# A change to a kernel

A Trainium2 kernel in raw Bass. Each change is traced through the code before it is run; then its result is given, and at the end why.

## The inputs

From the reference program:

~~~python
D_MODEL = 1024
BATCH = 1
SEQ = 512
DEPTH = 1
DEC_BATCH = 8
DEC_SEQ = 1
PAST_LEN = 4096
PAGE_SIZE = 128
D_RNN = D_MODEL
RG_BLOCKS = 16
RG_BW = D_RNN // RG_BLOCKS
CONV_W = 4
RG_C = 8.0
GLA_HEADS = 4
GLA_DK = D_MODEL // 2
GLA_DV = D_MODEL
GLA_DKH = GLA_DK // GLA_HEADS
GLA_DVH = GLA_DV // GLA_HEADS
GLA_RANK = 16
GLA_TAU = 16.0
GLA_CHUNK = 64
N_GROUPS = 4
EXP_PER_GROUP = 8
N_EXPERTS = N_GROUPS * EXP_PER_GROUP
D_EXPERT = 512
TOP_K = 2
MOE_BLOCK = 128
ALPHA = (2.0 * DEPTH) ** 0.25
BETA = (8.0 * DEPTH) ** -0.25
LN_EPS = 1e-5
RMS_EPS = 1e-6
N_IN = 2 * D_RNN + 2 * GLA_DK + 2 * GLA_DV + GLA_RANK + 2 * D_MODEL
kernel_name = 'hawk_gla_hiermoe_deepnorm_adaln_step'
F32 = jnp.float32
~~~

The reference program's inputs, by name, type and shape:

~~~text
x_prompt: float32 [1, 512, 1024]
x_sample: float32 [8, 1, 1024]
state_conv: float32 [1, 8, 3, 1024]
state_rglru: float32 [1, 8, 1024]
state_gla: float32 [1, 8, 4, 128, 256]
c_prompt: float32 [1, 1024]
c_sample: float32 [8, 1024]
w_mod: float32 [1, 1024, 6144]
b_mod: float32 [1, 6144]
w_in: float32 [1, 1024, 7184]
b_in: float32 [1, 7184]
conv_w: float32 [1, 4, 1024]
conv_b: float32 [1, 1024]
rg_wa: float32 [1, 16, 64, 64]
rg_ba: float32 [1, 1024]
rg_wx: float32 [1, 16, 64, 64]
rg_bx: float32 [1, 1024]
rg_lambda: float32 [1, 1024]
gla_wa2: float32 [1, 16, 512]
gla_ba: float32 [1, 512]
gla_norm_g: float32 [1, 256]
p_a: float32 [1, 1024, 1024]
p_b: float32 [1, 1024, 1024]
w_o: float32 [1, 1024, 1024]
ln1_g: float32 [1, 1024]
ln1_b: float32 [1, 1024]
w_grp: float32 [1, 1024, 4]
b_grp: float32 [1, 4]
w_exp: float32 [1, 1024, 32]
b_exp: float32 [1, 32]
we_gate: float32 [1, 32, 1024, 512]
we_up: float32 [1, 32, 1024, 512]
we_down: float32 [1, 32, 512, 1024]
ln2_g: float32 [1, 1024]
ln2_b: float32 [1, 1024]
~~~

## The kernel

This version passes the check below. Parts that the changes do not touch are left out, as marked.

~~~python
from contextlib import ExitStack
import concourse.bass as bass
from concourse import mybir
F32 = mybir.dt.float32
I32 = mybir.dt.int32
ACT = mybir.ActivationFunctionType
ALU = mybir.AluOpType
AX = mybir.AxisListType.X
P = 128
D = 1024
KD = D // P
T = 512
NS = 8
NT = T + NS
HALF = NT // 2
TILES = 5
ORDER = (4, 0, 1, 2, 3)
CONV = 4
HEADS = 4
DKH = 128
DVH = 256
CH = 64
NCH = T // CH
RANK = 16
TAU = 16.0
NG = 4
EPG = 8
NE = NG * EPG
DE = 512
CAP = 64
PAIRS = 2 * NT
NBLK = 48
TW = NBLK + 2
SPLITS = 9
OOB = 1 << 20
ALPHA = 2.0 ** 0.25
LN_EPS = 1e-5
RMS_EPS = 1e-6
BIG = 1e30
WT = KD * 512
R_C = 0
R_CONVST = 9
R_H0 = 33
R_CONVW = 41
R_CONVB = 45
R_BA = 46
R_BX = 47
R_LAM = 48
R_BIN = 49
R_MISC = 56
ROWS = 57
EARLY_MOD = 4
LATE_MOD = {("rx", 1): 4, ("rx", 3): 5, ("ry", 1): 6, ("ry", 3): 7, ("rx", 5): 8, ("rx", 7): 9, ("ry", 5): 10, ("ry", 7): 11}
def plan_jobs():
    jobs = [("pack", 0), ("xt", 0), ("xt", 1)]
    for m in range(3):
        jobs += [("mod", m), ("xt", m + 2)]
    jobs += [("mod", 3), ("modT", 0)]
    for g in range(2):
        for c in range(4 * g, 4 * g + 4):
            jobs.append(("rx", c))
            if c % 2:
                jobs.append(("mod", LATE_MOD[("rx", c)]))
        for c in range(4 * g, 4 * g + 4):
            jobs += [("ry", c), ("ra", c), ("ri", c)]
            if c % 2:
                jobs.append(("mod", LATE_MOD[("ry", c)]))
    jobs += [("qk", c) for c in range(8)] + [("al", 0)] + [("la", c) for c in range(HEADS)]
    for c in range(8):
        jobs.append(("v", c))
        if c:
            jobs.append(("vt", c - 1))
    jobs.append(("vt", 7))
    jobs += [("kt", i) for i in range(4)]
    for n in range(NCH):
        jobs += [("ds", n), ("gg", n), ("os", n)]
    for c in range(4):
        jobs += [("ga", c), ("ss", c)]
    jobs += [("pa", c) for c in range(4)]
    for a, b, g in (("ga", "pa", 1), ("gb", "pb", 0), ("gb", "pb", 1)):
        jobs += [(a, c) for c in range(4 * g, 4 * g + 4)] + [(b, c) for c in range(4 * g, 4 * g + 4)]
    jobs += [("rlT", 0), ("hlT", 0)]
    for p in range(TILES):
        jobs.append(("wo", ORDER[p]))
        if p >= 1:
            jobs += [("ht", ORDER[p - 1]), ("lg", ORDER[p - 1])]
    jobs += [("ht", ORDER[4]), ("lg", ORDER[4]), ("rk", 0), ("plan", 0), ("table", 0)]
    return jobs
JOBS = plan_jobs()
INDEX = {job: n for n, job in enumerate(JOBS)}
WTILES = ([("w_mod", m * 512) for m in range(EARLY_MOD)]
          + [("w_in", c) for c in (0, 1024, 512, 1536, 2048, 2560, 3072, 3584, 4096, 4608)]
          + [("w_in", 5136), ("p_a", 0), ("w_in", 5136 + 512), ("p_a", 512)]
          + [("w_in", 6160), ("p_b", 0), ("w_in", 6160 + 512), ("p_b", 512)]
          + [("w_o", 0), ("w_o", 512)])
MOD_TILES = EARLY_MOD
def ring_slot(t):
    if t == len(WTILES) - 1:
        return 2
    return t % 3 if t < MOD_TILES else (t + 1) % 2
def ring_plan():
    last, turns, plan = {}, {}, []
    for t in range(len(WTILES)):
        s = ring_slot(t)
        turns[s] = turns.get(s, 0) + 1
        plan.append((s, last.get(s), turns[s]))
        last[s] = t
    return plan
RING = ring_plan()
def build(nc, t, outs):
    (y_prompt, y_sample, new_conv_p, new_rg_p, new_gla_p, new_conv_s, new_rg_s, new_gla_s) = outs
    hf_dram = nc.dram_tensor("hf_scratch", (NT, D), F32, kind="Internal").ap()
    mod_dram = nc.dram_tensor("mod_scratch", (9, 6 * D), F32, kind="Internal").ap()
    vs_dram = nc.dram_tensor("v_scratch", (NS, D), F32, kind="Internal").ap()
    pair_dram = nc.dram_tensor("pair_scratch", (PAIRS, D), F32, kind="Internal").ap()
    with ExitStack() as ctx:
        def sem(name):
            return ctx.enter_context(nc.semaphore(name))
        MEM = 53100
        mem = ctx.enter_context(nc.sbuf_tensor("mem", [P, MEM], F32))
        ps = ctx.enter_context(nc.psum_tensor("ps", [P, 8, 512], F32))
        def area(at, *shape):
            n = 1
            for s in shape:
                n *= s
            v = mem[:, at:at + n]
            if len(shape) == 2:
                v = v.rearrange("p (a b) -> p a b", b=shape[1])
            if len(shape) == 3:
                v = v.rearrange("p (a b c) -> p a b c", b=shape[1], c=shape[2])
            return v
        ring = [area(s * WT, KD, 512) for s in range(6)]
        B = 3 * WT
        hT = area(B, KD, NT)
        O = area(B + 4160, KD, NT)
        TB = B + 8320
        xn = [area(TB + 1024 * j, D) for j in range(2)]
        packrows = area(TB + 2048, D)
        v_tok = area(2 * WT, 4, D)
        bd = [area(2 * WT + 1024 * j, KD, P) for j in range(2)]
        x_tok = area(6 * WT, TILES, D)
        mod_sb = area(6 * WT + 5120, 6 * D)
        G = area(6 * WT + 5120, KD, NT)
        A0 = 6 * WT + 5120 + 6144
        A = area(A0, KD, NT)
        Q = area(A0 + 4160, KD, NT)
        mod_w = area(A0 + 4160, KD, 512)
        Z0 = A0 + 8320
        Z = area(Z0, KD, NT)
        L = area(Z0, HEADS, NT)
        K2 = area(Z0 + 2080, HEADS, NT)
        EX = area(TB, HEADS, NT)
# ... lines 153 to 157 left out
        S = [area(Z0, HEADS, DVH), area(Z0 + 1040, HEADS, DVH)]
# ... lines 159 to 179 left out
        def keep(*shape):
            n = 1
            for s in shape:
                n *= s
            v = area(small[0], *shape)
            small[0] += n
            assert small[0] <= MEM, small[0]
            return v
        ident = keep(P)
        ones = keep(P)
# ... lines 190 to 216 left out
        def rtmp(*shape):
            n = 1
            for s in shape:
                n *= s
            v = area(rt[0], *shape)
            rt[0] += n
            assert rt[0] <= TB + 3968
            return v
        LG = rtmp(TILES, NG + NE)
# ... lines 226 to 233 left out
        OH = rtmp(TILES, 2, NE)
        M = rtmp(TILES, NE)
        rank = rtmp(TILES, NE)
        before = rtmp(TILES + 1, NE)
        cnt = rtmp(5, NE)
        hits = rtmp(NE)
        plan_f = rtmp(5)
        plan_i = rtmp(6).bitcast(I32)
        row = rtmp(2)
# ... lines 243 to 252 left out
        blk_f = rtmp(NBLK)
        iota_i = rtmp(64)
        plan = area(Z0 + 3720, 5 * NBLK + 4).bitcast(I32)
        BLK_SLOT, BLK_IN0, BLK_IN1, LD_EXPERT, LD_AFTER = (k * NBLK for k in range(5))
        N_BLK, N_LD, N_EVEN, N_ODD = (5 * NBLK + k for k in range(4))
# ... lines 258 to 260 left out
        idx = area(Z0 + 3584, TW, 2).bitcast(I32)
# ... lines 262 to 337 left out
        plan_ready = sem("plan_ready")
        named_ready = sem("named_ready")
        idx_ready = sem("idx_ready")
        blocks_ready = sem("blocks_ready")
# ... lines 342 to 367 left out
        STARTS_AT_ONE = [s for l in (xt_done, xT_ready, act_ready, tr_done, acT_ready, y_ready)
                         for s in l]
        def rows(i):
            return P if i < 4 else NS
        def slot_banks(job):
            s = 2 * (INDEX[job] % 3)
            return ps[:, s:s + 2, :]
        def two_halves(job):
            return slot_banks(job)[:, :, 0:HALF]
        def halves(v):
            return v.rearrange("p (h n) -> p h n", h=2)
        def await_job(eng, job):
            eng.wait_ge(job_done, INDEX[job] + 1)
        def freed(job):
            return slot_free[INDEX[job] % 3]
        block = ctx.enter_context(nc.Block())
        @block.sync
        def _(sp):
            sp.dma_start(x_tok[0:NS, 4, :], t["x_sample"].rearrange("b o d -> (b o) d")).then_inc(x_in, 16)
            sp.dma_start(x_tok[:, 0:4, :], t["x_prompt"][0].rearrange("(i p) d -> p i d", p=P)).then_inc(x_in, 16)
            def load_tile(n):
                name, col = WTILES[n]
                s, before, _ = RING[n]
                if before is not None:
                    sp.wait_ge(w_used, before + 1)
                sp.dma_start(ring[s], t[name][0][:, col:col + 512].rearrange("(k p) n -> p k n", p=P))\
                  .then_inc(w_in_slot[s], 16)
            def load_late_mod(m):
                if m > EARLY_MOD:
                    sp.wait_ge(job_done, INDEX[("mod", m - 1)] + 1)
                sp.dma_start(mod_w[:], t["w_mod"][0][:, m * 512:(m + 1) * 512].rearrange("(k p) n -> p k n", p=P))\
                  .then_inc(mod_w_in, 16)
# ... lines 400 to 410 left out
            def load_state(b):
                if b >= 2:
                    sp.wait_ge(st_out[b % 2], 16 * (b // 2))
                    sp.wait_ge(job_done, INDEX[("os", b - 2)] + 1)
                else:
                    sp.wait_ge(job_done, INDEX[("kt", 3)] + 1)
                    sp.wait_ge(kt_ready, 1)
                sp.dma_start(st[b % 2], t["state_gla"][0, b].rearrange("h k v -> k h v")).then_inc(st_in[b % 2], 16)
# ... lines 419 to 427 left out
            def load_v(b):
                sp.dma_start(vb.rearrange("p h w -> p (h w)"), vs_dram[b:b + 1, :].to_broadcast([P, D])).then_inc(vb_in, 16)
# ... lines 430 to 463 left out
            def load_expert(slot, m, e):
                w = t[("we_gate", "we_up", "we_down")[m]][0, bass.ds(e, 1) if not isinstance(e, int) else slice(e, e + 1)]
                to = ring[3 * slot + m]
                if m < 2:
                    sp.dma_start(to, w.rearrange("o (p k) n -> p (o k) n", p=P)).then_inc(we_in[3 * slot + m], 16)
                else:
                    sp.dma_start(to.rearrange("p k n -> p (k n)"), w.rearrange("o (p k) n -> p (o k n)", p=P))\
                      .then_inc(we_in[3 * slot + m], 16)
            def store_hf(p):
                i = ORDER[p]
                sp.wait_ge(hf_ready, p + 1)
                sp.dma_start(hf_dram[i * P:i * P + rows(i), :], hf[p % 2][0:rows(i), :]).then_inc(hf_out[p % 2], 16)
            for p in range(4):
                store_hf(p)
            sp.wait_ge(job_done, INDEX[("wo", ORDER[4])] + 1)
            load_expert(0, 0, 0)
            load_expert(0, 1, 0)
            load_expert(0, 2, 0)
            load_expert(1, 0, 1)
            store_hf(4)
            sp.wait_ge(job_done, INDEX[("lg", ORDER[4])] + 1)
            load_expert(1, 1, 1)
            sp.wait_ge(idx_ready, 1)
            for j in range(2):
                sp.wait_ge(xg_in[j], 16)
            load_expert(1, 2, 1)
            sp.wait_ge(blocks_ready, 1)
            sp.wait_ge(started, 1)
            n = sp.value_load(plan[0:1, N_LD:N_LD + 1], min_val=0, max_val=NE)
            with sp.Fori(1, NE // 2) as i:
                for j in range(2):
                    with sp.If(n > i * 2 + j):
                        e = sp.value_load(plan[0:1, bass.ds(i * 2 + (j + LD_EXPERT), 1)], min_val=0, max_val=NE - 1)
                        after = sp.value_load(plan[0:1, bass.ds(i * 2 + (j + LD_AFTER), 1)], min_val=0, max_val=NBLK)
                        for m in range(3):
                            if m != 1:
                                sp.wait_ge(gu_done if m == 0 else dn_done, after + 2)
                                sp.sem_inc(sp_turns, 1)
                            sp.wait_ge(we_in[3 * j + m], i * 16 + 16 * j)
                            load_expert(j, m, e)
            for j, at in ((0, N_EVEN), (1, N_ODD)):
                m = sp.value_load(plan[0:1, at:at + 1], min_val=0, max_val=NBLK // 2)
                sp.wait_ge(moved[j], m * 16 + 16)
                sp.sem_inc(sp_turns, 1)
            for i in ORDER:
                r = rows(i)
                sp.dma_start(yp[i][0:r], pair_dram[2 * P * i:2 * P * i + 2 * r, :].rearrange("(p k) d -> p k d", k=2))\
                  .then_inc(yp_in[i], 16)
            for p, i in enumerate(ORDER):
                sp.wait_ge(y_out_ready, p + 1)
                r = rows(i)
# ... lines 515 to 521 left out
        def _(pool):
            steps = [0]
            def link(ins):
                steps[0] += 1
                ins.then_inc(pool_step, 1)
                pool.wait_ge(pool_step, steps[0])
            link(pool.memset(packrows[0:ROWS, :], 0.0))
            pool.sem_inc(rows_clear, 1)
            link(pool.memset(ident[:], 0.0))
            link(pool.memset(ones[:], 1.0))
            link(pool.memset(maskT[:], 1.0))
            link(pool.affine_select(out=ident[:], in_=ident[:], compare_op=ALU.not_equal, fill=1.0, base=0,
                               pattern=[[-1, P]], channel_multiplier=1))
            link(pool.affine_select(out=upper[:], in_=ones[:], compare_op=ALU.is_ge, fill=0.0, base=-1,
                               pattern=[[1, P]], channel_multiplier=-1))
            link(pool.affine_select(out=sel8[0:9, :], in_=ones[0:9, :], compare_op=ALU.is_ge, fill=0.0, base=-8,
                               pattern=[[0, P]], channel_multiplier=1))
            for q in range(2):
# ... lines 540 to 585 left out
            for j in range(2):
                link(pool.memset(xg[j][0:CAP, :], 0.0))
            pool.wait_ge(idx_ready, 1)
            for j in range(2):
                pool.wait_ge(hf_out[j], 16 * (3 - j))
            def gather(j):
                pool.sem_inc(pool_turns, 1)
                pool.indirect_dma_start(xg[j][0:CAP, :], None, hf_dram,
                                        bass.IndirectOffsetOnAxis(ap=gidx[j][0:CAP, 0:1], axis=0),
                                        bounds_check=NT - 1, oob_is_err=False).then_inc(xg_in[j], 16)
            for j in range(2):
                pool.tensor_copy(gidx[j][0:CAP, :], idx[0:CAP, j, 0:1]).then_inc(gidx_copied, 1)
                pool.wait_ge(gidx_copied, j + 1)
                gather(j)
            pool.wait_ge(blocks_ready, 1)
            n = pool.value_load(plan[0:1, N_BLK:N_BLK + 1], min_val=0, max_val=NBLK)
            def column(b, c):
                return idx[0:CAP, bass.ds(b, 1), c:c + 1].rearrange("p o c -> p (o c)")
            def scatter(i, j):
                pool.wait_ge(moved[j], i * 16 + 16)
                pool.tensor_copy(sidx[j][0:CAP, :], column(i * 2 + j, 1)).then_inc(sidx_copied, 1)
                pool.wait_ge(sidx_copied, i * 2 + (j + 1))
                pool.wait_ge(y_ready[j], i * 2 + 3)
                pool.sem_inc(pool_turns, 1)
                pool.indirect_dma_start(
                    pair_dram, bass.IndirectOffsetOnAxis(ap=sidx[j][0:CAP, 0:1], axis=0),
                    yb[j][0:CAP, :], None, bounds_check=PAIRS - 1, oob_is_err=False).then_inc(moved[j], 16)
# ... lines 613 to 636 left out
        def _(sc):
            steps = [0]
            def link(ins):
                steps[0] += 1
                ins.then_inc(act_step, 1)
                sc.wait_ge(act_step, steps[0])
# ... lines 643 to 661 left out
            def root_x(i):
                sc.wait_ge(rstd_q, i + 1)
                sc.activation(mv[0:rows(i), 2:3], mv[0:rows(i), 1:2], ACT.Sqrt).then_inc(rstd_a, 1)
# ... lines 665 to 670 left out
            def copy_mod(m):
                await_job(sc, ("mod", m))
                for g in range(4):
                    ins = sc.activation(mod_sb[0:9, m * 512 + g * P:m * 512 + (g + 1) * P],
                                        slot_banks(("mod", m))[32 * g:32 * g + 9, 0, 0:P], ACT.Copy)
                    if g < 3:
                        ins.then_inc(mod_ready, 1)
                    else:
                        link(ins)
                sc.sem_inc(mod_ready, 1)
                sc.sem_inc(freed(("mod", m)), 1)
# ... lines 682 to 699 left out
            sc.activation(lam[:, 3, :], lam[:, 2, :], ACT.Ln, bias=1.0).then_inc(lam_a, 1)
            def evacuate(job, out, func, bias, ready, half_view=True):
                await_job(sc, job)
                src = two_halves(job)
                sc.activation(halves(out), src, func, bias=bias).then_inc(freed(job), 1)
                return ready
            def sqrt_step(c):
                sc.wait_ge(th_ready, c + 1)
                sc.activation(rg["sq"][c % 2], rg["th"][c % 2], ACT.Sqrt).then_inc(sqrt_ready, 1)
# ... lines 709 to 758 left out
            def copy_v(c):
                await_job(sc, ("v", c))
                if c >= 2:
                    await_job(sc, ("vt", c - 2))
                link(sc.activation(halves(vf[c % 2]), two_halves(("v", c)), ACT.Identity,
                                   bias=fp[:, c, R_BIN + 3:R_BIN + 4]))
                sc.sem_inc(freed(("v", c)), 1)
                sc.sem_inc(vf_ready, 1)
# ... lines 767 to 780 left out
            def gate(c):
                await_job(sc, ("gg", c))
                sc.activation(halves(G[:, c, :]), two_halves(("gg", c)), ACT.Silu, bias=fp[:, c, R_BIN + 4:R_BIN + 5])\
                  .then_inc(freed(("gg", c)), 1)
# ... lines 785 to 793 left out
            def square(h):
                if h >= 2:
                    await_job(sc, ("ss", h - 2))
                sc.activation(sq[h % 2], O[:, 2 * h:2 * h + 2, :], ACT.Square).then_inc(sq_ready, 1)
            def root(h):
                sc.wait_ge(var_ready, h + 1)
                sc.activation(rms[h % 2], rms[h % 2], ACT.Sqrt).then_inc(rms_ready, 1)
            def merge_gate(job, c):
                dst, row = (Z, 5) if job == "ga" else (Q, 6)
                await_job(sc, (job, c))
                link(sc.activation(halves(dst[:, c, :]), two_halves((job, c)), ACT.Sigmoid,
                                   bias=fp[:, c, R_BIN + row:R_BIN + row + 1]))
                sc.sem_inc(freed((job, c)), 1)
                sc.sem_inc(sig_ready, 1)
# ... lines 808 to 842 left out
            for p, i in enumerate(ORDER):
                for k in range(2):
                    sc.wait_ge(rstd_q, TILES + 2 * p + k + 1)
                    sc.activation(mv[0:rows(i), 2:3], mv[0:rows(i), 1:2], ACT.Sqrt).then_inc(rstd_a, 1)
                await_job(sc, ("ht", i))
                if p >= 2:
                    await_job(sc, ("lg", ORDER[p - 2]))
                v = slot_banks(("ht", i)).rearrange("p h (k n) -> p (h k) n", k=4)[:, :, 0:rows(i)]
                link(sc.activation(hfT[p % 2][:, :, 0:rows(i)], v, ACT.Copy))
                sc.sem_inc(freed(("ht", i)), 1)
# ... lines 853 to 856 left out
            sc.activation(g_m[:, 6, :], g_m[:, 5, :], ACT.Exp).then_inc(ge_a, 1)
            sc.wait_ge(blocks_ready, 1)
            sc.wait_ge(started, 1)
            sc.wait_ge(xt_done[0], 2)
# ... lines 861 to 876 left out
            def weigh(i):
                r = rows(i)
                sc.wait_ge(yp_in[i], 16)
                sc.activation(yp[i][0:r, 0, :], yp[i][0:r, 0, :], ACT.Copy, scale=wpair[0:r, i, 0:1]).then_inc(yw_ready, 1)
# ... lines 881 to 891 left out
        def _(v):
            steps = [0]
            def link(ins):
                steps[0] += 1
                ins.then_inc(dve_step, 1)
                v.wait_ge(dve_step, steps[0])
            roots = [0]
            def layer_stats(x, r, ask, answer):
                link(v.bn_stats(stats[0:r, 0, :], x[:, 0:512]))
                link(v.bn_stats(stats[0:r, 1, :], x[:, 512:1024]))
                link(v.bn_aggr(mv[0:r, 0:2], stats[0:r].rearrange("p a b -> p (a b)")))
                v.tensor_scalar_add(mv[0:r, 1:2], mv[0:r, 1:2], LN_EPS).then_inc(ask, 1)
                roots[0] += 1
                v.wait_ge(answer, roots[0])
                link(v.reciprocal(mv[0:r, 3:4], mv[0:r, 2:3]))
            def normalise(out, x, r):
                return v.tensor_scalar(out, x, mv[0:r, 0:1], mv[0:r, 3:4], ALU.subtract, ALU.mult)
# ... lines 909 to 991 left out
            def copy_vt(c):
                await_job(v, ("vt", c))
                b = slot_banks(("vt", c))
                link(v.tensor_copy(v_tok[:, :, c * P:(c + 1) * P], b[:, 0, :].rearrange("p (i n) -> p i n", i=4)))
                link(v.tensor_copy(v_samp[0:NS, c * P:(c + 1) * P], b[0:NS, 1, 0:P]))
                v.sem_inc(freed(("vt", c)), 1)
                v.sem_inc(vt_ready, 1)
# ... lines 999 to 1040 left out
            def variance(h):
                await_job(v, ("ss", h))
                link(v.tensor_scalar(halves(rms[h % 2]), two_halves(("ss", h)), 1.0 / DVH, RMS_EPS, ALU.mult, ALU.add))
                v.sem_inc(freed(("ss", h)), 1)
                v.sem_inc(var_ready, 1)
            def rescale(h):
                v.wait_ge(rms_ready, h + 1)
                link(v.reciprocal(rms[h % 2][:], rms[h % 2][:]))
                for d in range(2):
                    link(v.scalar_tensor_tensor(O[:, 2 * h + d, :], O[:, 2 * h + d, :], fp[:, 4 + d, R_MISC:R_MISC + 1],
                                                rms[h % 2][:], ALU.mult, ALU.mult))
            def gate(c):
                link(v.tensor_tensor(O[:, c, :], O[:, c, :], G[:, c, :], ALU.mult))
                v.sem_inc(yb_ready, 1)
# ... lines 1055 to 1078 left out
            def modvec(k, i):
                return bc[:, k, :] if i < 4 else mod_sb[0:NS, (2 + k) * D:(3 + k) * D]
            def add_route_bias(i):
                r = rows(i)
                await_job(v, ("lg", i))
                if i == 4:
                    v.wait_ge(iotas, 1)
                link(v.tensor_tensor(LG[0:r, i, :], slot_banks(("lg", i))[0:r, 0, 0:NG + NE], route_b[0:r, :], ALU.add))
                v.sem_inc(freed(("lg", i)), 1)
            v.wait_ge(lnp_in, 32)
            for p, i in enumerate(ORDER):
# ... lines 1090 to 1096 left out
                else:
                    await_job(v, ("wo", i))
                    link(v.tensor_tensor(uh, slot_banks(("wo", i))[0:r], modvec(0, i).rearrange("p (h n) -> p h n", h=2),
                                         ALU.mult))
                    v.sem_inc(freed(("wo", i)), 1)
# ... lines 1102 to 1107 left out
                if p >= 2:
                    v.wait_ge(hf_out[p % 2], 16 * (p // 2))
                    await_job(v, ("ht", ORDER[p - 2]))
                h = hf[p % 2][0:r, :]
                link(normalise(h, x, r))
# ... lines 1113 to 1115 left out
                if p >= 1:
                    add_route_bias(ORDER[p - 1])
            add_route_bias(ORDER[4])
            v.wait_ge(iotas, 1)
            GL = LG[:, :, 0:NG]
            EL = LG[:, :, NG:NG + NE].rearrange("p t (g e) -> p t g e", g=NG)
# ... lines 1122 to 1124 left out
            def first_of(eq, jb, low, oh, n):
                link(v.tensor_tensor(eq, eq, jb, ALU.mult))
                link(v.tensor_reduce(low, eq, AX, ALU.min))
                link(v.tensor_tensor(oh, jb, bro(low, n), ALU.is_equal))
            link(v.tensor_reduce(g_m[:, 0, :], GL, AX, ALU.max))
            link(v.tensor_tensor(g_e[:], GL, bro(g_m[:, 0, :], NG), ALU.subtract))
            v.sem_inc(ge_q, 1)
            link(v.tensor_tensor(g_eq[:], GL, bro(g_m[:, 0, :], NG), ALU.is_equal))
            link(v.tensor_tensor(g_eq[:], g_eq[:], j4b, ALU.mult))
            link(v.tensor_reduce(g_m[:, 1, :], g_eq[:], AX, ALU.min))
            link(v.tensor_tensor(g_eq[:], j4b, bro(g_m[:, 1, :], NG), ALU.is_equal))
            v.wait_ge(ge_a, 1)
            link(v.tensor_reduce(g_m[:, 2, :], g_e[:], AX, ALU.add))
            link(v.reciprocal(g_m[:, 2, :], g_m[:, 2, :]))
            mlg = ml.rearrange("p t (g e) -> p t g e", g=NG)
# ... lines 1140 to 1144 left out
            for k in range(2):
                link(v.tensor_reduce(g_m[:, 3 + k, :], ml[:], AX, ALU.max))
                link(v.tensor_tensor(e_eq[:], ml[:], bro(g_m[:, 3 + k, :], NE), ALU.is_equal))
                first_of(e_eq[:], j32b, g_m[:, 7, :], OH[:, :, k, :], NE)
# ... lines 1149 to 1154 left out
            v.wait_ge(ge_a, 2)
            link(v.tensor_scalar_add(g_m[:, 8, :], g_m[:, 6, :], 1.0))
            link(v.reciprocal(g_m[:, 8, :], g_m[:, 8, :]))
            link(v.tensor_tensor(wpair[:, :, 0], g_m[:, 8, :], g_m[:, 2, :], ALU.mult))
            link(v.tensor_tensor(wpair[:, :, 1], wpair[:, :, 0], g_m[:, 6, :], ALU.mult))
            await_job(v, ("rk", 0))
            rk = slot_banks(("rk", 0))[:, :, 0:TILES * NE].rearrange("p h (t e) -> p h t e", e=NE)
            for i in range(TILES):
                link(v.tensor_tensor(before[:, i + 1, :], before[:, i, :], rk[:, 1, i, :], ALU.add))
            link(v.tensor_tensor(rank[:], rk[:, 0], before[:, 0:TILES, :], ALU.add))
            cb = before[:, TILES, :].unsqueeze(2).to_broadcast([P, NE, SPLITS])
            link(v.tensor_tensor(many[:], cb, m64.unsqueeze(1).to_broadcast([P, NE, SPLITS]), ALU.is_gt))
            link(v.tensor_reduce(cnt[:, 0, :], many[:], AX, ALU.add))
            link(v.tensor_tensor_scan(cnt[:, 1, :], ones[:, 0:NE], cnt[:, 0, :], 0.0, ALU.mult, ALU.add))
            link(v.tensor_tensor(cnt[:, 2, :], cnt[:, 1, :], cnt[:, 0, :], ALU.subtract))
            link(v.tensor_scalar_min(cnt[:, 3, :], cnt[:, 0, :], 1.0))
            link(v.tensor_scalar(cnt[:, 3, 0:2], cnt[:, 0, 0:2], 0.0, 1.0, ALU.mult, ALU.add))
            link(v.tensor_tensor_scan(cnt[:, 4, :], ones[:, 0:NE], cnt[:, 3, :], 0.0, ALU.mult, ALU.add))
            for k, value, limit, weight in (
                    (0, cnt[:, 1, :], row[:, 0:1], cnt[:, 3, :]),
                    (3, cnt[:, 4, :], row[:, 0:1], ones[:, 0:NE]),
                    (4, cnt[:, 4, :], row[:, 1:2], cnt[:, 0, :])):
                link(v.scalar_tensor_tensor(hits[:], value, limit, weight, ALU.is_le, ALU.mult))
                link(v.tensor_reduce(plan_f[:, k:k + 1], hits[:], AX, ALU.add))
            link(v.tensor_scalar_min(plan_f[:, 3:4], plan_f[:, 3:4], float(NE - 1)))
            link(v.tensor_copy(plan_i[:, 0:1], plan_f[:, 0:1]))
            link(v.tensor_single_scalar(plan_i[:, 1:2], plan_i[:, 0:1], 1, ALU.bitwise_and))
            link(v.tensor_scalar_mul(plan_f[:, 0:1], plan_i[:, 1:2], float(3 * WT)))
            for k in range(2):
                link(v.tensor_scalar_add(plan_i[:, 2 + k:3 + k], plan_i[:, 0:1], 2 + k))
            link(v.tensor_single_scalar(plan_i[:, 4:6], plan_i[:, 2:4], 1, ALU.logical_shift_right))
            link(v.tensor_copy(plan_f[:, 1:3], plan_i[:, 4:6]))
            v.sem_inc(plan_ready, 1)
            for k in range(2):
                link(v.tensor_tensor(prod[:, :, k, :], OH[:, :, k, :], rank[:], ALU.mult))
            link(v.tensor_reduce(r1[:], prod[:], AX, ALU.add))
            for k in range(2):
                link(v.tensor_tensor(prod[:, :, k, :], OH[:, :, k, :],
                                     cnt[:, 2, :].unsqueeze(1).to_broadcast([P, TILES, NE]), ALU.mult))
            link(v.tensor_reduce(b1[:], prod[:], AX, ALU.add))
            flat = lambda a: a.rearrange("p t k -> p (t k)")
            wide = lambda a, m: flat(a).unsqueeze(2).to_broadcast([P, 2 * TILES, m])
            link(v.tensor_tensor(ge[:], wide(r1, SPLITS - 1),
                                 m64[:, 1:SPLITS].unsqueeze(1).to_broadcast([P, 2 * TILES, SPLITS - 1]), ALU.is_ge))
            link(v.tensor_reduce(flat(q1), ge[:], AX, ALU.add))
            link(v.scalar_tensor_tensor(place[:], q1[:], -float(CAP), r1[:], ALU.mult, ALU.add))
            link(v.tensor_tensor(block_no[:], b1[:], q1[:], ALU.add))
            link(v.tensor_tensor(place_oh[:], wide(place, CAP), place_no.unsqueeze(1).to_broadcast([P, 2 * TILES, CAP]),
                                 ALU.is_equal))
            link(v.tensor_tensor(block_oh[:], wide(block_no, NBLK), blk_f.unsqueeze(1).to_broadcast([P, 2 * TILES, NBLK]),
                                 ALU.is_equal))
            for m in range(2):
                link(v.tensor_tensor(named[:, :, :, m], block_oh[:], wide(names[:, m], NBLK), ALU.mult))
            v.sem_inc(named_ready, 1)
            await_job(v, ("plan", 0))
            link(v.tensor_copy(plan[0:1, 0:5 * NBLK], slot_banks(("plan", 0))[0:1, 0, 0:5 * NBLK]))
            link(v.tensor_copy(plan[0:1, N_BLK:N_BLK + 1], cnt[0:1, 1, NE - 1:NE]))
            link(v.tensor_copy(plan[0:1, N_LD:N_LD + 1], cnt[0:1, 4, NE - 1:NE]))
            for k in range(2):
                link(v.tensor_scalar_add(plan_i[0:1, k:k + 1], plan[0:1, N_BLK:N_BLK + 1], 1 - k))
            link(v.tensor_single_scalar(plan[0:1, N_EVEN:N_EVEN + 2], plan_i[0:1, 0:2], 1, ALU.logical_shift_right))
            v.sem_inc(blocks_ready, 1)
            await_job(v, ("table", 0))
            link(v.tensor_scalar_add(idx[0:CAP, 0:NBLK, :],
                                     slot_banks(("table", 0))[0:CAP, 0, 0:2 * NBLK].rearrange("p (b c) -> p b c", c=2), float(OOB)))
            link(v.tensor_scalar(idx[0:CAP, NBLK:TW, :], blk_f[0:CAP, 0:2 * (TW - NBLK)].rearrange("p (b c) -> p b c", c=2),
                                 0.0, float(OOB), ALU.mult, ALU.add))
            v.sem_inc(idx_ready, 1)
            n = v.value_load(plan[0:1, N_BLK:N_BLK + 1], min_val=0, max_val=NBLK)
            def take_result(i, j):
                v.wait_ge(dn_done, i * 2 + (j + 3))
                v.wait_ge(moved[j], i * 16 + 16)
                for q in range(2):
                    v.tensor_copy(yb[j][0:CAP, q * 512:(q + 1) * 512], ps[CAP * q:CAP * q + CAP, 4 + j, :])\
                     .then_inc(y_ready[j], 1)
            def two_blocks(i):
                for j in range(2):
                    with v.If(n > i * 2 + j):
                        v.wait_ge(sg_ready[j], i + 1)
                        v.wait_ge(tr_done[j], i + 1)
                        v.tensor_tensor(act[j][0:CAP, :], sg[j][CAP:2 * CAP, :], ps[CAP:2 * CAP, 2 + j, :], ALU.mult)\
                         .then_inc(act_ready[j], 1)
                    if j == 1:
# ... lines 1238 to 1242 left out
            two_blocks(0)
            with v.Fori(1, NBLK // 2) as i:
                two_blocks(i)
            for p, i in enumerate(ORDER):
                r = rows(i)
                x = x_tok[0:r, i, :]
# ... lines 1249 to 1263 left out
        def _(pe):
            def start(job):
                n = INDEX[job]
                if n >= 3:
                    pe.wait_ge(slot_free[n % 3], n // 3)
                return slot_banks(job)
            def done(ins):
                ins.then_inc(job_done, 1)
            tiles = [0]
            def weight_tile():
                s, _, turn = RING[tiles[0]]
                tiles[0] += 1
                pe.wait_ge(w_in_slot[s], 16 * turn)
                return ring[s]
            def tile_used():
                pe.sem_inc(w_used, 1)
            def project_half(out, h, w, col, m, src):
                for k in range(KD):
                    ins = pe.matmul(out[0:m, h, 0:HALF], w[:, k, col:col + m], src[:, k, h * HALF:(h + 1) * HALF],
                                    start=(k == 0), stop=(k == KD - 1))
                return ins
            def project(job, w, col, m, src):
                out = start(job)
                for h in range(2):
                    ins = project_half(out, h, w, col, m, src)
                done(ins)
            pe.wait_ge(pack_in, 16 * 14)
            pe.wait_ge(consts, 1)
# ... lines 1292 to 1295 left out
            def transpose_x(i):
                out = start(("xt", i))
                pe.wait_ge(xn_ready, i + 1)
                r = rows(i)
                for k in range(KD):
                    ins = pe.transpose(out[:, k // 4, (k % 4) * P:(k % 4) * P + r], xn[i % 2][0:r, k * P:(k + 1) * P],
                                       ident[0:r, 0:r])
                done(ins)
            def modulation(m, w):
                out = start(("mod", m))
                for k in range(KD + 1):
                    for g in range(4):
                        o = out[32 * g:32 * g + 9, 0, 0:P]
                        if k < KD:
                            pe.matmul(o, cs[:, k, :], w[:, k, g * P:(g + 1) * P], start=(k == 0), stop=False)
                        else:
                            ins = pe.matmul(o, ones[0:1, 0:9], mod_sb[0:1, m * 512 + g * P:m * 512 + (g + 1) * P],
                                            start=False, stop=True)
                done(ins)
            def late_modulation(job):
                if job in LATE_MOD:
                    m = LATE_MOD[job]
                    pe.wait_ge(mod_w_in, 16 * (m - EARLY_MOD + 1))
                    modulation(m, mod_w)
# ... lines 1320 to 1336 left out
            def last_of_tile(job):
                pe.wait_ge(job_done, INDEX[job] + 1)
                tile_used()
# ... lines 1340 to 1374 left out
            def v_transpose(c):
                pe.wait_ge(vf_ready, c + 1)
                out = start(("vt", c))
                for i in range(4):
                    pe.transpose(out[:, 0, i * P:(i + 1) * P], vf[c % 2][:, i * P:(i + 1) * P], ident[:])
                done(pe.transpose(out[0:NS, 1, 0:P], vf[c % 2][:, T:NT], ident[:]))
# ... lines 1381 to 1397 left out
            for n in range(NCH):
# ... lines 1399 to 1433 left out
                for hd in range(8):
                    ins = pe.matmul(out[:, 0, hd:hd + 1], st[n % 2][:, hd // 2, (hd % 2) * P:(hd % 2 + 1) * P],
                                    qs[:, hd // 2, n:n + 1], start=True, stop=True)
                done(ins)
            def squares(h):
                pe.wait_ge(sq_ready, h + 1)
                out = start(("ss", h))
                for half in range(2):
                    for d in range(2):
                        ins = pe.matmul(out[:, half, 0:HALF], ones[:], sq[h % 2][:, d, half * HALF:(half + 1) * HALF],
                                        start=(d == 0), stop=(d == 1))
                done(ins)
            for a, b, src, ready in (("ga", "pa", A, ya_ready), ("gb", "pb", O, yb_ready)):
                for g in range(2):
# ... lines 1448 to 1458 left out
            for job, src, m in (("rlT", rl, 11), ("hlT", hl, 9)):
                out = start((job, 0))
                for k in range(KD):
                    ins = pe.transpose(out[0:m, k // 4, (k % 4) * P:(k % 4 + 1) * P], src[:, k, :], ident[:])
                done(ins)
            def route(p):
                i = ORDER[p]
                r = rows(i)
                pe.wait_ge(hf_ready, p + 1)
                out = start(("ht", i))
                for k in range(KD):
                    ins = pe.transpose(out[:, k // 4, (k % 4) * P:(k % 4) * P + r], hf[p % 2][0:r, k * P:(k + 1) * P],
                                       ident[0:r, 0:r])
                done(ins)
                pe.wait_ge(hfT_ready, p + 1)
                out = start(("lg", i))
                for k in range(KD):
                    ins = pe.matmul(out[0:r, 0, 0:NG + NE], hfT[p % 2][:, k, 0:r], route_w[:, k, :],
                                    start=(k == 0), stop=(k == KD - 1))
                done(ins)
            pe.wait_ge(z_ready, KD)
            wo = [weight_tile(), weight_tile()]
            for p, i in enumerate(ORDER):
                r = rows(i)
                out = start(("wo", i))
# ... lines 1484 to 1488 left out
                                            start=(k == 0), stop=(k == KD - 1))
                for h in range(2 if i < 4 else 0):
                    for k in range(KD):
                        ins = pe.matmul(out[0:r, h, :], Z[:, k, i * P:i * P + r], wo[h][:, k, :],
                                        start=(k == 0), stop=(k == KD - 1))
                done(ins)
                if p >= 1:
                    route(p - 1)
            route(4)
            pe.wait_ge(m_ready, 1)
            out = start(("rk", 0))
            for h, w in enumerate((upper, ones)):
                pe.matmul(out[:, h, 0:4 * NE], w[:], M[:, 0:4, :].rearrange("p t e -> p (t e)"), start=True, stop=True)
                ins = pe.matmul(out[:, h, 4 * NE:5 * NE], w[0:NS, :], M[0:NS, 4, :], start=True, stop=True)
            done(ins)
            pe.wait_ge(plan_ready, 1)
            out = start(("plan", 0))
            for k in range(5):
                ins = pe.matmul(out[0:1, 0, k * NBLK:(k + 1) * NBLK], plan_f[:, k:k + 1], ident[:, 0:NBLK],
                                start=True, stop=True)
            done(ins)
            pe.wait_ge(named_ready, 1)
            out = start(("table", 0))
            for n in range(2 * TILES):
                r = rows(n // 2)
                ins = pe.matmul(out[0:CAP, 0, 0:2 * NBLK], place_oh[0:r, n, :], named[0:r, n].rearrange("p b c -> p (b c)"),
                                start=(n == 0), stop=(n == 2 * TILES - 1))
            done(ins)
            def transpose_rows(j):
                pe.sem_inc(pe_turns, 1)
                for k in range(KD):
                    ins = pe.transpose(ps[:, j, k * CAP:(k + 1) * CAP],
                                       xg[j][0:CAP, :].rearrange("s (p k) -> s k p", k=KD)[:, k, :], ident[0:CAP, 0:CAP])
                ins.then_inc(xt_done[j], 1)
            def gate_up(j, slot):
                for k in range(KD):
                    for q in range(2):
                        ins = pe.matmul(ps[CAP * q:CAP * q + CAP, 2 + j, :], xT[j][:, k, :], ring[3 * slot + q][:, k, :],
                                        start=(k == 0), stop=(k == KD - 1))
                ins.then_inc(gu_done, 1)
            def down(j, slot):
                wd = ring[3 * slot + 2].rearrange("p k n -> p (k n)").rearrange("p (k n) -> p k n", k=4)
                for k in range(4):
                    for q in range(2):
                        ins = pe.matmul(ps[CAP * q:CAP * q + CAP, 4 + j, :], acT[j][:, k, :],
                                        wd[:, k, q * 512:(q + 1) * 512], start=(k == 0), stop=(k == 3))
                ins.then_inc(dn_done, 1)
            pe.wait_ge(started, 1)
            pe.wait_ge(blocks_ready, 1)
            pe.wait_ge(xg_in[0], 16)
            transpose_rows(0)
            n = pe.value_load(plan[0:1, N_BLK:N_BLK + 1], min_val=0, max_val=NBLK)
            def weights_of(b):
                return (pe.value_load(plan[0:1, bass.ds(b + BLK_SLOT, 1)], min_val=0, max_val=3 * WT),
                        pe.value_load(plan[0:1, bass.ds(b + BLK_IN0, 1)], min_val=1, max_val=NE),
                        pe.value_load(plan[0:1, bass.ds(b + BLK_IN1, 1)], min_val=1, max_val=NE))
            def finish(i, j):
                pe.wait_ge(acT_ready[j], i + 2)
                pe.wait_ge(y_ready[j], i * 2 + 1)
                lies, in0, in1 = weights_of(i * 2 + j)
                pe.wait_ge(we_in[2], in0 * 16)
                pe.wait_ge(we_in[5], in1 * 16)
                for slot in range(2):
                    with pe.If(lies < 1 if slot == 0 else lies > 0):
                        down(j, slot)
            def two_blocks(i):
                for j in range(2):
# ... lines 1556 to 1574 left out
                    with pe.If(n > i * 2 + j):
# ... lines 1576 to 1578 left out
                        for k in range(4):
                            ins = pe.transpose(ps[:, 6 + j, k * CAP:(k + 1) * CAP],
                                               act[j][0:CAP, :].rearrange("s (p k) -> s k p", k=4)[:, k, :],
                                               ident[0:CAP, 0:CAP])
                        ins.then_inc(tr_done[j], 1)
            two_blocks(0)
            with pe.Fori(1, NBLK // 2) as i:
                two_blocks(i)
_INS = ["x_prompt", "x_sample", "state_conv", "state_rglru", "state_gla", "c_prompt", "c_sample", "w_mod", "b_mod",
# ... lines 1588 to 1590 left out
_OUTS = [(1, T, D), (NS, 1, D), (1, 1, CONV - 1, D), (1, 1, D), (1, 1, HEADS, DKH, DVH), (1, NS, CONV - 1, D),
         (1, NS, D), (1, NS, HEADS, DKH, DVH)]
def kernel(**inputs):
# ... lines 1594 to 1598 left out
    for name in _INS:
        a = np.ascontiguousarray(inputs[name])
        arrays[f"in_{name}"] = a
        t[name] = nc.dram_tensor(f"in_{name}", a.shape, mybir.dt.from_np(a.dtype), kind="ExternalInput").ap()
    outs = [nc.dram_tensor(f"out_{i}", s, F32, kind="ExternalOutput").ap() for i, s in enumerate(_OUTS)]
# ... lines 1604 to 1607 left out
~~~

## The check

Each version is built for the chip and then run in the instruction-level simulator with its race detector on. The run must end, and the outputs must be finite and agree with the reference within bounds. A version can fail by a data race, a semaphore race, a deadlock, NaN or inf, wrong values, a read of memory that it has not written, or a refusal by the build. The simulator fills memory that was never written with NaN and refuses most reads of bytes that still belong to an earlier tile.

## Change 1, to the kernel above

~~~diff
--- before.py
+++ after.py
@@ -84,7 +84,7 @@
         jobs.append(("wo", ORDER[p]))
         if p >= 1:
             jobs += [("ht", ORDER[p - 1]), ("lg", ORDER[p - 1])]
-    jobs += [("ht", ORDER[4]), ("lg", ORDER[4]), ("rk", 0), ("plan", 0), ("table", 0)]
+    jobs += [("ht", ORDER[4]), ("lg", ORDER[4]), ("rk", 0), ("table", 0), ("plan", 0)]
     return jobs
 JOBS = plan_jobs()
 INDEX = {job: n for n, job in enumerate(JOBS)}
@@ -483,11 +483,10 @@
             store_hf(4)
             sp.wait_ge(job_done, INDEX[("lg", ORDER[4])] + 1)
             load_expert(1, 1, 1)
-            sp.wait_ge(idx_ready, 1)
+            sp.wait_ge(blocks_ready, 1)
             for j in range(2):
                 sp.wait_ge(xg_in[j], 16)
             load_expert(1, 2, 1)
-            sp.wait_ge(blocks_ready, 1)
             sp.wait_ge(started, 1)
             n = sp.value_load(plan[0:1, N_LD:N_LD + 1], min_val=0, max_val=NE)
             with sp.Fori(1, NE // 2) as i:
@@ -1167,24 +1166,6 @@
             link(v.tensor_reduce(cnt[:, 0, :], many[:], AX, ALU.add))
             link(v.tensor_tensor_scan(cnt[:, 1, :], ones[:, 0:NE], cnt[:, 0, :], 0.0, ALU.mult, ALU.add))
             link(v.tensor_tensor(cnt[:, 2, :], cnt[:, 1, :], cnt[:, 0, :], ALU.subtract))
-            link(v.tensor_scalar_min(cnt[:, 3, :], cnt[:, 0, :], 1.0))
-            link(v.tensor_scalar(cnt[:, 3, 0:2], cnt[:, 0, 0:2], 0.0, 1.0, ALU.mult, ALU.add))
-            link(v.tensor_tensor_scan(cnt[:, 4, :], ones[:, 0:NE], cnt[:, 3, :], 0.0, ALU.mult, ALU.add))
-            for k, value, limit, weight in (
-                    (0, cnt[:, 1, :], row[:, 0:1], cnt[:, 3, :]),
-                    (3, cnt[:, 4, :], row[:, 0:1], ones[:, 0:NE]),
-                    (4, cnt[:, 4, :], row[:, 1:2], cnt[:, 0, :])):
-                link(v.scalar_tensor_tensor(hits[:], value, limit, weight, ALU.is_le, ALU.mult))
-                link(v.tensor_reduce(plan_f[:, k:k + 1], hits[:], AX, ALU.add))
-            link(v.tensor_scalar_min(plan_f[:, 3:4], plan_f[:, 3:4], float(NE - 1)))
-            link(v.tensor_copy(plan_i[:, 0:1], plan_f[:, 0:1]))
-            link(v.tensor_single_scalar(plan_i[:, 1:2], plan_i[:, 0:1], 1, ALU.bitwise_and))
-            link(v.tensor_scalar_mul(plan_f[:, 0:1], plan_i[:, 1:2], float(3 * WT)))
-            for k in range(2):
-                link(v.tensor_scalar_add(plan_i[:, 2 + k:3 + k], plan_i[:, 0:1], 2 + k))
-            link(v.tensor_single_scalar(plan_i[:, 4:6], plan_i[:, 2:4], 1, ALU.logical_shift_right))
-            link(v.tensor_copy(plan_f[:, 1:3], plan_i[:, 4:6]))
-            v.sem_inc(plan_ready, 1)
             for k in range(2):
                 link(v.tensor_tensor(prod[:, :, k, :], OH[:, :, k, :], rank[:], ALU.mult))
             link(v.tensor_reduce(r1[:], prod[:], AX, ALU.add))
@@ -1206,6 +1187,30 @@
             for m in range(2):
                 link(v.tensor_tensor(named[:, :, :, m], block_oh[:], wide(names[:, m], NBLK), ALU.mult))
             v.sem_inc(named_ready, 1)
+            link(v.tensor_scalar_min(cnt[:, 3, :], cnt[:, 0, :], 1.0))
+            link(v.tensor_scalar(cnt[:, 3, 0:2], cnt[:, 0, 0:2], 0.0, 1.0, ALU.mult, ALU.add))
+            link(v.tensor_tensor_scan(cnt[:, 4, :], ones[:, 0:NE], cnt[:, 3, :], 0.0, ALU.mult, ALU.add))
+            for k, value, limit, weight in (
+                    (0, cnt[:, 1, :], row[:, 0:1], cnt[:, 3, :]),
+                    (3, cnt[:, 4, :], row[:, 0:1], ones[:, 0:NE]),
+                    (4, cnt[:, 4, :], row[:, 1:2], cnt[:, 0, :])):
+                link(v.scalar_tensor_tensor(hits[:], value, limit, weight, ALU.is_le, ALU.mult))
+                link(v.tensor_reduce(plan_f[:, k:k + 1], hits[:], AX, ALU.add))
+            link(v.tensor_scalar_min(plan_f[:, 3:4], plan_f[:, 3:4], float(NE - 1)))
+            link(v.tensor_copy(plan_i[:, 0:1], plan_f[:, 0:1]))
+            link(v.tensor_single_scalar(plan_i[:, 1:2], plan_i[:, 0:1], 1, ALU.bitwise_and))
+            link(v.tensor_scalar_mul(plan_f[:, 0:1], plan_i[:, 1:2], float(3 * WT)))
+            for k in range(2):
+                link(v.tensor_scalar_add(plan_i[:, 2 + k:3 + k], plan_i[:, 0:1], 2 + k))
+            link(v.tensor_single_scalar(plan_i[:, 4:6], plan_i[:, 2:4], 1, ALU.logical_shift_right))
+            link(v.tensor_copy(plan_f[:, 1:3], plan_i[:, 4:6]))
+            v.sem_inc(plan_ready, 1)
+            await_job(v, ("table", 0))
+            link(v.tensor_scalar_add(idx[0:CAP, 0:NBLK, :],
+                                     slot_banks(("table", 0))[0:CAP, 0, 0:2 * NBLK].rearrange("p (b c) -> p b c", c=2), float(OOB)))
+            link(v.tensor_scalar(idx[0:CAP, NBLK:TW, :], blk_f[0:CAP, 0:2 * (TW - NBLK)].rearrange("p (b c) -> p b c", c=2),
+                                 0.0, float(OOB), ALU.mult, ALU.add))
+            v.sem_inc(idx_ready, 1)
             await_job(v, ("plan", 0))
             link(v.tensor_copy(plan[0:1, 0:5 * NBLK], slot_banks(("plan", 0))[0:1, 0, 0:5 * NBLK]))
             link(v.tensor_copy(plan[0:1, N_BLK:N_BLK + 1], cnt[0:1, 1, NE - 1:NE]))
@@ -1214,12 +1219,6 @@
                 link(v.tensor_scalar_add(plan_i[0:1, k:k + 1], plan[0:1, N_BLK:N_BLK + 1], 1 - k))
             link(v.tensor_single_scalar(plan[0:1, N_EVEN:N_EVEN + 2], plan_i[0:1, 0:2], 1, ALU.logical_shift_right))
             v.sem_inc(blocks_ready, 1)
-            await_job(v, ("table", 0))
-            link(v.tensor_scalar_add(idx[0:CAP, 0:NBLK, :],
-                                     slot_banks(("table", 0))[0:CAP, 0, 0:2 * NBLK].rearrange("p (b c) -> p b c", c=2), float(OOB)))
-            link(v.tensor_scalar(idx[0:CAP, NBLK:TW, :], blk_f[0:CAP, 0:2 * (TW - NBLK)].rearrange("p (b c) -> p b c", c=2),
-                                 0.0, float(OOB), ALU.mult, ALU.add))
-            v.sem_inc(idx_ready, 1)
             n = v.value_load(plan[0:1, N_BLK:N_BLK + 1], min_val=0, max_val=NBLK)
             def take_result(i, j):
                 v.wait_ge(dn_done, i * 2 + (j + 3))
@@ -1501,18 +1500,18 @@
                 pe.matmul(out[:, h, 0:4 * NE], w[:], M[:, 0:4, :].rearrange("p t e -> p (t e)"), start=True, stop=True)
                 ins = pe.matmul(out[:, h, 4 * NE:5 * NE], w[0:NS, :], M[0:NS, 4, :], start=True, stop=True)
             done(ins)
-            pe.wait_ge(plan_ready, 1)
-            out = start(("plan", 0))
-            for k in range(5):
-                ins = pe.matmul(out[0:1, 0, k * NBLK:(k + 1) * NBLK], plan_f[:, k:k + 1], ident[:, 0:NBLK],
-                                start=True, stop=True)
-            done(ins)
             pe.wait_ge(named_ready, 1)
             out = start(("table", 0))
             for n in range(2 * TILES):
                 r = rows(n // 2)
                 ins = pe.matmul(out[0:CAP, 0, 0:2 * NBLK], place_oh[0:r, n, :], named[0:r, n].rearrange("p b c -> p (b c)"),
                                 start=(n == 0), stop=(n == 2 * TILES - 1))
+            done(ins)
+            pe.wait_ge(plan_ready, 1)
+            out = start(("plan", 0))
+            for k in range(5):
+                ins = pe.matmul(out[0:1, 0, k * NBLK:(k + 1) * NBLK], plan_f[:, k:k + 1], ident[:, 0:NBLK],
+                                start=True, stop=True)
             done(ins)
             def transpose_rows(j):
                 pe.sem_inc(pe_turns, 1)
~~~

### Trace

1. Hunks, in order.
 - `plan_jobs`: the tail becomes rk, table, plan. This moves `INDEX`, `slot_banks` and `await_job` targets for two jobs.
 - SP: `idx_ready` wait replaced by an earlier `blocks_ready` wait, ahead of `load_expert(1, 2, 1)` (ring[5]).
 - DVE: the block making `cnt[:, 3]`, `cnt[:, 4]`, `hits`, `plan_f`, `plan_i` and `plan_ready` moves after `named_ready`.
 - DVE: the table evacuation into `idx`, with `idx_ready`, moves before the plan evacuation and `blocks_ready`.
 - PE: the table matmuls move before the plan matmuls.

2. Does PE issue order match `JOBS`? With rk at index R, `JOBS` ends ht=R-2, lg=R-1, rk=R, table=R+1, plan=R+2. PE runs rk, table, plan, each with one `done(ins)`. So `job_done` reaches R+2 at table and R+3 at plan, exactly what `await_job` asks. Counts agree.

3. Slots: table now takes ht's slot, (R+1)%3, and plan takes lg's, (R+2)%3. `start` waits for `slot_free[n % 3] >= n // 3`. The ht slot is freed by ScalarE's `sc.sem_inc(freed(("ht", i)), 1)`, the lg slot by DVE in `add_route_bias(ORDER[4])`. Both come before routing and need nothing from the moved code, so neither start blocks.

4. Can a PSUM bank be touched by two engines at once? While DVE reads the table slot, PE may write the plan slot. The three slots are banks 0-1, 2-3, 4-5, so these differ. The rk slot is read by DVE before `named_ready`, and table and plan do not use it. The five plan matmuls are closed groups on disjoint columns of 48; the table's ten matmuls form one group in its own bank. No group has its bits cleared midway.

5. Is there a wait cycle? DVE: `named_ready`, then `plan_ready`, then waits for table. PE: `named_ready`, table, `plan_ready`, plan. DVE then waits for plan. Each wait's producer is already past. SP waits for `blocks_ready` and then `xg_in`; Pool issues its gathers after `idx_ready`, which precedes `blocks_ready`. It ends.

6. Moved reads on DVE. The block needs `cnt[:, 0]` and `cnt[:, 1]`, still written above it by linked instructions, and `row` and `ones`, made earlier. Between the old and new place, `b1` reads only `cnt[:, 2]`, and nothing printed reads `plan_f`, `hits` or `cnt[:, 3:5]`. These are separate `rtmp` pieces. `link` waits after every instruction, so `plan_ready` follows the completed last `plan_f` write. `v.wait_ge(iotas, 1)` stays above.

7. Does ring[5] get overwritten too early? ring[5] is words 20480-24576; TB = 12288 + 8320 = 20608, and `rtmp` ends by TB + 3968 = 24576. So the load lands on `cnt`, `plan_i`, `plan_f` and `blk_f`. Formerly `idx_ready` was DVE's last planning signal; now `blocks_ready` is. It follows the linked read of `blk_f` for `idx`, the linked uses of `cnt` and `plan_i`, and, through the two `await_job`s, PE's reads of `plan_f`. SP waits on exactly that signal. Leaving the old wait in place alone would have raced; the swap covers it.

8. Who relied on `idx_ready` meaning that the plan was finished? Pool's gathers now run while DVE makes `plan`. They write `gidx` and `xg[j][0:CAP]`. The `xg` memset already precedes `pool.wait_ge(idx_ready, 1)`, so `xg` could not depend on that wait. The placement of `gidx` is left out. Pool reads `plan` only after its own `blocks_ready` wait.

9. PE's `transpose_rows(0)` writes bank 0, which may be a planning slot. It waits for `blocks_ready`, now after both evacuations, and for `xg_in[0]`. ScalarE also waits for `blocks_ready`. Any reader of `idx` after `blocks_ready` is now better covered.

10. Does `idx` collide with `plan`? `idx` is 100 words from Z0+3584, ending at 3684; `plan` starts at Z0+3720. Disjoint, so writing order is free. `idx` values do not depend on the plan, and the plan's arithmetic is unchanged.

11. Weighing: no fault found. The riskiest access is the ring[5] load over the scratch, closed by `sp.wait_ge(blocks_ready, 1)`, whose increment is now the last planning step. The residue is unprinted placement of `gidx` and the Pool lines before the memset. The forecast is a pass.

Verdict before the run: it passes the check (chance of passing: 90 in 100).

### Result

The version passed the check.

## Why change 1 passed

A near version failed with a data race:

~~~text
RaceCondition: Single-core race (core 0)
WRITE(mem) without proper synchronization with prior op READ(mem) which is PE instruction #2231, but this WRITE is only synchronized with PE instructions through #2230. The current op is SDMA packets on HWDGE queue of SP (qSPDynamicHW) engines 0,1,2,3,4,5,6,7,8,9,10,11,12,13,14,15 (#77 on engine 0).
Prior Instruction I-5619 :  PE Matmult wait:S[slot_free1]>=54 out=[dt.float32@ps_set+1024:[[4096, 1], [1, 48]]] in=[dt.float32@mem_set+48320:[[53100, 128], [1, 48]], dt.float32@mem_set+22277:[[53100, 128], [1, 1]]] start_tensor_calc=True stop_tensor_calc=True tile_size=(128, 32) tile_position=(0, 0) 
[cut]
~~~

From that version to this one:

~~~diff
--- before.py
+++ after.py
@@ -484,9 +484,8 @@
             sp.wait_ge(job_done, INDEX[("lg", ORDER[4])] + 1)
             load_expert(1, 1, 1)
-            sp.wait_ge(idx_ready, 1)
+            sp.wait_ge(blocks_ready, 1)
             for j in range(2):
                 sp.wait_ge(xg_in[j], 16)
             load_expert(1, 2, 1)
-            sp.wait_ge(blocks_ready, 1)
             sp.wait_ge(started, 1)
             n = sp.value_load(plan[0:1, N_LD:N_LD + 1], min_val=0, max_val=NE)
~~~

Planning scratch overlaps expert weights. `ring[5]` spans words 20480 to 24576, and `rtmp` pieces stay below TB + 3968 = 24576; the message places one plan operand at `mem_set+22277`. `load_expert(1, 2, 1)` overwrites that scratch, so its wait must follow the last planning reader.

With plan moved after table, `idx_ready` no longer does: DVE raises it after awaiting table, while the plan matmuls may still read `plan_f`. The `xg_in` waits add nothing, since the gathers start from `idx_ready`.

The near version kept `sp.wait_ge(idx_ready, 1)` before the load and waited on `blocks_ready` only after it. Its message shows an SP-queue write unordered with PE #2231, a matmul with a [1, 48] output and a one-column operand: likely the first plan matmul against this load.

Here `sp.wait_ge(blocks_ready, 1)` precedes the load. DVE increments it after `await_job(v, ("plan", 0))`, so PE's reads are done, and after its own linked reads. The kernel before the change was safe with `idx_ready` because table, and its await, came last. That a DMA overwriting scratch must wait for the last reader, when that reader is a compute instruction of another engine, follows from the code and the message.

On a chip. No chip run of this version is shown, and a pass in the simulator leaves that open.

The trace in hindsight. The forecast was right. Step 7 decided it, and even said the old wait "would have raced", which the near version's run confirms. The slots in steps 3 and 4 fit the message: plan waits `slot_free1>=54` and writes `ps_set+1024`, bank 2, so table has banks 0-1. Step 6 took `row` as "made earlier" and step 8 left the placement of `gidx` open; both rest on left-out lines, and the pass settles them for the simulator only.

To carry over. When two planning stages swap order, find which semaphore now marks the last read of their shared scratch, and check that a DMA reusing those bytes waits on that one, not on the signal that used to come last.
